# A change to a kernel

A Trainium2 kernel in raw Bass. Each change is traced through the code before it is run; then its result is given, and at the end why.

## The inputs

From the reference program:

~~~python
D_MODEL = 1024
BATCH = 1
SEQ = 256
DEPTH = 1
N_MEM = 256
D_MIX = D_MODEL
DN_HEADS = 4
DN_HEAD_DIM = 128
DN_WIDTH = DN_HEADS * DN_HEAD_DIM
CONV_WIDTH = 4
CHUNK = 64
S5_WIDTH = D_MIX - DN_WIDTH
S5_CH_PER_GROUP = 16
S5_GROUPS = S5_WIDTH // S5_CH_PER_GROUP
S5_STATE = 64
X_HEADS = 4
X_HEAD_DIM = D_MODEL // X_HEADS
D_FF = -(-8 * D_MODEL // (3 * 256)) * 256
EPS = 1e-6
OFF_Q = 0
OFF_K = OFF_Q + DN_WIDTH
OFF_V = OFF_K + DN_WIDTH
OFF_Z = OFF_V + DN_WIDTH
OFF_A = OFF_Z + DN_WIDTH
OFF_B = OFF_A + DN_HEADS
OFF_U = OFF_B + DN_HEADS
D_IN = OFF_U + S5_WIDTH
DEPTH_2 = 2
HEAD_DIM = 64
N_HEADS = D_MODEL // HEAD_DIM
N_SB_HEADS = N_HEADS // 2
N_MOBA_HEADS = N_HEADS - N_SB_HEADS
N_FOX_HEADS = N_HEADS
Q_BLOCK = 128
MOBA_BLOCK = 256
MOBA_TOPK = 3
ROPE_THETA = 10000.0
MEM_LEN = 256
XA_HEADS = 4
XA_HEAD_DIM = 64
XA_DIM = XA_HEADS * XA_HEAD_DIM
D_FF_2 = 2816
CONV_WIDTH_2 = 3
RMS_EPS = 1e-6
NEG_INF = -1e9
N_EVEN = (DEPTH_2 + 1) // 2
N_ODD = DEPTH_2 // 2
def setup_inputs(seed=0):
    out = dict(first_inputs(seed))
    for name, value in second_inputs(seed + 1).items():
        if name != "x":
            out[name + "_2"] = value
    return out
def setup_inputs(seed=0):
    import zlib
    import numpy as np
    out = dict(_drawn_inputs(seed))
    spreads = {}
    factors = {'norm_mix_g': 3.097,
     'dn_norm_g': 4.849,
     's5_a_re': 8.0,
     's5_a_im': 3.014,
     's5_b_re': 4.348,
     's5_b_im': 4.272,
     's5_c_re': 4.276,
     's5_c_im': 4.274,
     's5_log_dt': 3.15,
     's5_b_glu': 8.0,
     'norm_x_g': 8.0,
     'norm_mem_g': 8.0,
     'norm_ffn_g': 3.123,
     'norm_mix_g_2': 3.486,
     'norm_xa_g_2': 8.0,
     'norm_mem_g_2': 8.0,
     'norm_ffn_g_2': 2.951,
     'ffn_conv_b_2': 2.914,
     'final_norm_g_2': 2.791}
    for name, (base, spread) in spreads.items():
        noise = np.random.default_rng([zlib.crc32(name.encode()), seed]).standard_normal(out[name].shape)
        drawn = base * np.exp(spread * noise) if base else spread * noise
        out[name] = __import__('jax').numpy.asarray(drawn.astype(out[name].dtype))
    for name, factor in factors.items():
        out[name] = (out[name] * factor).astype(out[name].dtype)
    return out
~~~

## The kernel

This version passes the check below. Parts that the changes do not touch are left out, as marked.

~~~python
import itertools
from contextlib import ExitStack
import numpy as np
import concourse.bass as bass
from concourse import mybir
P = 128
T = 256
D = 1024
KD = D // P
TT = T // P
F32, F32R, BF16, I32 = mybir.dt.float32, mybir.dt.float32r, mybir.dt.bfloat16, mybir.dt.int32
ACT = mybir.ActivationFunctionType
# ... lines 13 to 15 left out
NF = 22
# ... lines 17 to 49 left out
SLOT = {x: s for s, x in enumerate(in_turn())}
ROW_OF = [ROW[name] + j for name, j in SLOT]
FIRST = {name: SLOT[name, 0] for name in ROW}
SHAPE = {name: (k, m) for name, _, k, m in LINEARS}
KIND = {name: kind for name, kind, _, _ in LINEARS}
STEPS = [(name, j) for name in ("w_in", "m_k1", "m_v1", "m_k0", "m_v0", "x_v", "x_k")
         for j in range(SHAPE[name][0] * SHAPE[name][1] // 8)]
ARG_AT = {4 + 3 * n: n for n in range(8)}
IN_AT = {5 + 3 * n: n for n in range(8)}
# ... lines 59 to 76 stand in the diff
ROPE_Q_AT = {2 * p + 1: p for p in range(4, 8)}
ROPE_K_AT = {2 * p + 2: p for p in range(4, 8)}
MOBA_SCORES_AT = {2 * p + 3: p for p in range(4, 8)}
# ... lines 80 to 89 left out
for _name, _w in [("g_mix", 8), ("g_x", 8), ("g_mem", 8), ("g_ffn", 8), ("g_fin", 8), ("g2_mix0", 8), ("g2_mix1", 8),
# ... lines 91 to 93 left out
                  ("dt_bias", 1), ("fox_b", 1),
# ... lines 95 to 145 left out
    def inc(self, label, *events, by=1):
        sem = self.sem(label)
        self.counts[label] += by
        for e in events:
            assert e not in self.events, e
            self.events[e] = (label, self.counts[label])
        return sem, by
    def at(self, event):
        if self.known is None:
            return self.sem("first_pass"), 1
        label, value = self.known[event]
        return self.sem(label), value
# ... lines 158 to 168 left out
def build(nc, io, known):
    with ExitStack() as ctx:
        sig = Signals(nc, ctx, known)
        inc, at, last = sig.inc, sig.at, sig.last
# ... lines 173 to 189 left out
        RC = sb("rstd_cols", [P, 3, TT])
        SQ = sb("squares", [P, 2, T])
        SMALL = sb("small", [P, 512])
        ONES_D = sb("ones_d", [P, P])
        MEM_SQ = sb("mem_squares", [P, 2, T])
# ... lines 195 to 197 left out
        bank = [PS[:, i, :] for i in range(8)]
# ... lines 199 to 207 left out
        def par(name, i=0, rows=slice(0, P), n=1):
            return PARS[rows, PAR[name] + i:PAR[name] + i + n]
# ... lines 210 to 214 left out
        eps_c, one_c, half_pi_c = con("eps", 1), con("one", 1), con("half_pi", 1)
# ... lines 216 to 236 left out
        CAX = area(8192, 16, 32)
# ... lines 238 to 241 left out
        ABBT = V1F[:, 0:1024].rearrange("p (a b c) -> p a b c", a=2, b=4)
        CARE, NCARE = (V1F[:, 1024 + 512 * i:1536 + 512 * i].rearrange("p (a b) -> p a b", a=16) for i in range(2))
        NCAIM = area(15360, 16, 32)
        LAG0 = area(15872, 4, 32)
# ... lines 246 to 249 left out
        BBT = area(17920, 2, 4, P)
# ... lines 251 to 264 left out
        GATE = sb("gates", [P, 2, T])
# ... lines 266 to 290 left out
        def _(sp):
            sp.dma_start(PARS[:], io["pars"]).then_inc(*inc("pars_landed", "pars", by=16))
            sp.dma_start(H[:], io["x"]).then_inc(*inc("x_landed", "x", by=16))
            for s in range(SLOTS):
# ... lines 295 to 301 left out
                if s == 5:
                    sp.dma_start(MEM1, io["mem1"]).then_inc(*inc("mem1_landed", "mem1", by=16))
                    sp.dma_start(MEM2, io["mem2"]).then_inc(*inc("mem2_landed", "mem2", by=16))
# ... lines 305 to 318 left out
        def _(pe):
# ... lines 320 to 408 left out
            def s5_turn():
# ... lines 410 to 416 left out
                ins.then_inc(*inc("s5_pe", "s5_turned"))
            def s5_lag0():
                pe.wait_ge(*at("s5_cneg"))
                for c, to in ((0, CRE), (1, CIM)):
                    for t in range(16):
                        q = 32 * (t % 4)
                        ins = mm(bank[5][q:q + 32, 32 * (t // 4):32 * (t // 4) + 32], BB[c][:, t, :], to[:, t, :],
                                 start=c == 0 and t < 4, stop=c == 1, tile_position=(0, q), skip_group_check=True)
                ins.then_inc(*inc("s5_pe", "s5_lag0_ps"))
            def s5_in(n):
                if n:
                    pe.wait_ge(*at(("s5_v", n - 1)))
                pe.wait_ge(*at("s5_bbt"))
                pe.wait_ge(*at(("u", n // 2)))
                for c in range(2):
                    for half, w in enumerate((ABBT, BBT)):
# ... lines 433 to 437 left out
                ins.then_inc(*inc("s5_pe", ("s5_bu", n)))
            def s5_out(g):
# ... lines 440 to 446 stand in the diff
                for t, q, _, _ in tiles:
                    mm(even[q:q + 32, :], LAG0[q:q + 32, g, :], U[q:q + 32, g, 0:P], start=True, stop=False,
                       tile_position=(q, q), skip_group_check=True)
                for i, (c, ca) in enumerate(((CRE, CARE), (NCRE, NCARE), (CIM, NCAIM), (CIM, NCAIM))):
# ... lines 451 to 504 left out
            def delta_y(l):
                pe.wait_ge(*at(("bk", min(l, 4))))
                if l:
                    pe.wait_ge(*at(("x", l)))
                b = take(("y", l))
                for n in range(8):
                    if l < 5:
                        for q, r in enumerate(BAND):
                            ins = mm(b[r, 32 * n:32 * n + 32], DTC[l % 3][r, n, :],
                                     XC[r, n, :] if l else con("ident32", 32, rows=r), start=True, stop=True,
                                     tile_position=(32 * q, 32 * q), skip_group_check=True)
                    elif l == 5:
                        for q in (0, 2):
                            ins = mm(b[BAND[q + 1], 32 * n:32 * n + 32], LT[BAND[q], n, 32 * q + 32:32 * q + 64],
                                     XC[BAND[q], n, :], start=True, stop=True, tile_position=(32 * q, 32 * q + 32),
                                     skip_group_check=True)
                    else:
                        ins = mm(b[64:128, 64 * n:64 * n + 64], LT[0:64, n, 64:128], X64[0:64, n, :], start=True,
                                 stop=True, tile_position=(0, 64), skip_group_check=True)
                ins.then_inc(*inc("delta_pe", ("y", l)))
# ... lines 525 to 583 left out
            def delta_on(i):
                pe.wait_ge(*at(("o_sq", i)))
                b = take(("on", i))
                mm(b[:, 0:T], con("ones_h", P), SQ[:, i % 2, :], start=True, stop=True).then_inc(
                    *inc("delta_pe", ("on", i)))
            def delta_vt():
                for half in range(2):
                    b = take(("vt", half))
# ... lines 592 to 594 left out
                    ins.then_inc(*inc("delta_pe", ("vt", half)))
                b = take("kt")
                for h in range(4):
                    ins = tp(b[:, h * P:(h + 1) * P], QKV[:, 4 + h, 0:P], ident)
                ins.then_inc(*inc("delta_pe", "kt"))
            for s, (name, j) in enumerate(STEPS):
# ... lines 601 to 607 stand in the diff
                                 stop=True, skip_group_check=True)
                    ins.then_inc(*inc("sums_done", ("sum", "mem2", KD - 1), ("sum", "mem1", KD - 1)))
                if s in OUT_AT:
                    s5_out(OUT_AT[s])
                middle = None
# ... lines 613 to 618 stand in the diff
                if s == KS_AT:
                    delta_ks()
                if s == VN1_AT:
                    delta_vn(1)
                if s == O1_AT:
                    delta_o1()
                for i in ON_AT.get(s, ()):
                    delta_on(i)
                if KIND[name] == "fm":
                    fm(name, j, x, lambda k: ("whole", ready, k), ahead_of={4: middle} if middle else ())
                else:
                    tok_slot(name, j, x, lambda k: ("whole", ready, k), middle=middle)
# ... lines 631 to 637 left out
                if s == 4:
                    s5_lag0()
                if s - 1 in L2_AT:
                    delta_l2(L2_AT[s - 1])
                if s == GATES_AT:
                    delta_gates()
                if s == BETA_AT:
# ... lines 645 to 662 stand in the diff
                    if name in ("m_o0", "m_o1") and m >= 2:
                        mean_square("f1" if name == "m_o0" else "f2", m - 2)
            residual("w_out", B, lambda k: ("mix_lo", "mix", k))
            HALF = (slice(0, 64), slice(64, 128))
# ... lines 667 to 676 left out
            def x_turn(h):
                pe.wait_ge(*at(("p", "xa", h)))
                for tt in range(TT):
                    for kt in range(TT):
                        ins = tp(bank[2 + h][:, kt * T + tt * P:kt * T + tt * P + P],
                                 XPROB[:, h % 2, tt, kt * P:(kt + 1) * P], ident)
# ... lines 683 to 929 left out
        def _(act):
            do = nc.scalar.activation
            done = [FIRST["x_v"]]
            def ahead(s):
                while done[0] <= min(s + SPLIT_SLOTS - 1, SLOTS - 1):
                    n = done[0]
                    act.wait_ge(*at(("w_raw", n)))
                    if not whole(n - SPLIT_SLOTS):
                        act.wait_ge(*at(("slot", n - SPLIT_SLOTS)))
                    do(WHI[:, n % SPLIT_SLOTS, :], RAW[:, n % RAW_SLOTS, :], ACT.Copy).then_inc(
                        *inc("w_hi_made", ("w_hi", n)))
                    done[0] += 1
# ... lines 942 to 945 left out
            def square(tag, m, src, ready, scale=1.0):
# ... lines 947 to 951 left out
                do(dst, src, ACT.Square, scale=scale).then_inc(*inc("squares", ("sq", tag, m)))
            def hi(tag, m, x, src, ready, after=None, key="a_hi"):
# ... lines 954 to 956 left out
                do(x[0][:, m, :], src, ACT.Copy).then_inc(*inc("input_hi", (key, tag, m)))
            def hi_gained(tag, m, x, src, g, ready):
                act.wait_ge(*at(ready))
                do(x[0][:, m, :], src, ACT.Copy, scale=par(g, m)).then_inc(*inc("input_hi", ("a_hi", tag, m)))
            def rstd(tag, dst, src=None, scale=1.0, rows=slice(0, P)):
                act.wait_ge(*at(("sum", tag, KD - 1)))
                do(dst, bank[2][:, 0:T] if src is None else src, ACT.Ln, bias=eps_c).then_inc(*inc("rstd", ("r_ln", tag)))
                act.wait_ge(*at(("r_ln", tag)))
                do(dst, dst, ACT.Exp, scale=-0.5).then_inc(*inc("rstd", ("r", tag)))
# ... lines 966 to 968 left out
            def s5_trig():
                act.wait_ge(*at("s5_turns"))
                do(SMALL[:, 96:112], SMALL[:, 80:96], ACT.Abs).then_inc(*inc("s5_act", "s5_abs"))
                do(SMALL[:, 112:128], SMALL[:, 80:96], ACT.Sin, scale=SIN_2PI)
                do(SMALL[:, 144:160], SMALL[:, 80:96], ACT.Sin, scale=SIN_2PI / 2)
                act.wait_ge(*at("s5_abs"))
                do(SMALL[:, 128:144], SMALL[:, 96:112], ACT.Sin, scale=-SIN_2PI, bias=par("half_pi")).then_inc(
                    *inc("s5_act", "s5_trig"))
            ln_exp()
            act.wait_ge(*at("pars"))
            do(SMALL[:, 0:16], par("log_dt", n=16), ACT.Exp).then_inc(*inc("s5_act", "s5_dt"))
            do(SMALL[0:4, 504:505], par("a_log", rows=slice(0, 4)), ACT.Exp).then_inc(*inc("s5_act", "exp_a_log"))
# ... lines 981 to 987 left out
            silu_set()
            act.wait_ge(*at("c_re"))
# ... lines 990 to 995 stand in the diff
            def s5_tables(n):
                er_, ei_ = TABLES[n % 2]
# ... lines 998 to 1000 left out
                do(ei_, TR, ACT.Sin, scale=SIN_2PI).then_inc(*inc("s5_act", ("s5_ei", n)))
                do(er_, TR, ACT.Abs).then_inc(*inc("s5_act", ("s5_eabs", n)))
                act.wait_ge(*at(("s5_eabs", n)))
                do(er_, er_, ACT.Sin, scale=-SIN_2PI, bias=half_pi_c).then_inc(*inc("s5_act", ("s5_e", n)))
            def conv_first(c):
                act.wait_ge(*at(("xs", c)))
                do(QKV[:, c, :], XS[:, c % 2, :], ACT.Copy, scale=par("conv_w", 36 + c)).then_inc(
# ... lines 1008 to 1011 left out
            def tok_out(name, nh, dst, i, tts=range(TT)):
                w = min(SHAPE[name][1], 4) * P
                for tt in tts:
                    act.wait_ge(*at((name, nh, tt)))
                    do(dst[:, tt, nh * w:(nh + 1) * w], acc((name, nh, tt))[:, 0:w], ACT.Copy,
                       scale=RC[:, i, tt:tt + 1]).then_inc(
                        *inc("tok_out", (name, "out", nh, tt), ("acc", (name, nh, tt))))
            turn = delta_banks(bank)
            def delta_l2_squares(i):
# ... lines 1021 to 1024 left out
                do(XS, QKV[:, 2 * i:2 * i + 2, :], ACT.Square).then_inc(*inc("delta_act", ("qk_sq", i)))
            def delta_l2_norm(i):
# ... lines 1027 to 1029 left out
                do(RN, turn[("l2", i)][0].rearrange("p (a b) -> p a b", a=2), ACT.Ln, bias=eps_c, scale=-1.0).then_inc(
                    *inc("delta_act", ("free", ("l2", i))))
                act.wait_ge(*last("delta_act"))
# ... lines 1033 to 1044 stand in the diff
                    act.wait_ge(*at(("dt_arg", half)))
                    do(DT[:, 4 * half:4 * half + 4, :], DT[:, 4 * half:4 * half + 4, :], ACT.Exp).then_inc(
                        *inc("delta_act", ("dt_exp", half)))
                    b = turn[("gb", half)][0].rearrange("p (a b) -> p a b", a=2)
                    do(E1[:, 2 * half:2 * half + 2, :], b[:, :, P:T], ACT.Exp).then_inc(
                        *inc("delta_act", ("free", ("gb", half))))
                act.wait_ge(*at("col_args"))
                do(SMALL[:, 436:444], SMALL[:, 436:444], ACT.Exp).then_inc(*inc("delta_act", "col_exps"))
            def delta_ys(l):
                b = turn[("y", l)][0]
                act.wait_ge(*at(("y", l)))
                if l < 6:
                    ins = do(YBC if l < 5 else Y5, b[:, 0:T].rearrange("p (a b) -> p a b", a=8), ACT.Copy)
                else:
                    ins = do(Y6[64:128, :, :], b[64:128, :].rearrange("p (a b) -> p a b", a=8), ACT.Copy)
                ins.then_inc(*inc("delta_act", ("ys", l), ("free", ("y", l))))
            def delta_s1():
                act.wait_ge(*at("s1"))
                do(S1, turn["s1"][0].rearrange("p (a b) -> p a b", a=4), ACT.Copy).then_inc(
                    *inc("delta_act", "s1s", ("free", "s1")))
            def delta_ot(c):
# ... lines 1066 to 1068 left out
                do(OT[:, :, c * P:(c + 1) * P], turn[("o", c)][0].rearrange("p (a b) -> p a b", a=4),
                   ACT.Copy).then_inc(*inc("delta_act", ("ot", c), ("free", ("o", c))))
            def delta_o_sq(i):
                if i >= 2:
                    act.wait_ge(*at(("on", i - 2)))
                act.wait_ge(*at(("ot", 1)))
                do(SQ[:, i % 2, :], OT[:, i, :], ACT.Square).then_inc(*inc("delta_act", ("o_sq", i)))
            def delta_on(i):
                act.wait_ge(*at(("on", i)))
                if i >= 2:
                    act.wait_ge(*at(("o_n", i - 2)))
                do(ORN[:, i % 2, :], turn[("on", i)][0][:, 0:T], ACT.Ln, bias=eps_c).then_inc(
                    *inc("delta_act", ("free", ("on", i))))
                act.wait_ge(*last("delta_act"))
                do(ORN[:, i % 2, :], ORN[:, i % 2, :], ACT.Exp, scale=-0.5).then_inc(*inc("delta_act", ("orn", i)))
            def delta_rhs():
                for half in range(2):
                    b = turn[("vt", half)][0]
                    act.wait_ge(*at(("vt", half)))
                    act.wait_ge(*at("cols_out"))
                    for i in range(4):
                        h, c = 2 * half + i // 2, i % 2
                        ins = do(RHS[:, 2 * h + c, :], b[:, i * P:(i + 1) * P], ACT.Copy,
                                 scale=SMALL[:, 420 + 8 * c + 4 + h:420 + 8 * c + 5 + h])
                    ins.then_inc(*inc("delta_act", ("rhs", half), ("free", ("vt", half))))
                act.wait_ge(*at("kt"))
                for h in range(4):
                    ins = do(KDEC[:, h, :], turn["kt"][0][:, h * P:(h + 1) * P], ACT.Copy,
                             scale=SMALL[:, 436 + h:437 + h])
                ins.then_inc(*inc("delta_act", "kdec", ("free", "kt")))
            def gained(tag, m, dst, src, g):
                act.wait_ge(*at(tag[0:4]))
                do(dst[:, m, :], src[:, m, :], ACT.Copy, scale=par(g, m)).then_inc(
                    *inc("mem_gained", ("whole", tag, m)))
            for s, (name, j) in enumerate(STEPS):
                if s in LEVEL_AT:
                    delta_ys(LEVEL_AT[s])
                if s == KS_AT:
                    delta_ot(0)
                if s == O1_AT:
                    delta_ot(1)
                    for i in range(2):
                        delta_o_sq(i)
                    ln_exp()
# ... lines 1113 to 1121 stand in the diff
                if 5 <= s < 17:
                    conv_first(s - 5)
                if 7 <= s < 19:
# ... lines 1125 to 1130 stand in the diff
                    m = MEM_SUMS_AT[s]
                    square("mem2", m, MEM2[:, m, :], "mem2")
                    square("mem1", m, MEM1[:, m, :], "mem1")
                if s in MEM2B_AT:
# ... lines 1135 to 1141 stand in the diff
                    silu_set()
                for m in MEM1_AT.get(s, ()):
                    act.wait_ge(*at("mem1"))
                    act.wait_ge(*at(("slot", FIRST["m_v1"] + 1)))
                    do(BH[:, m, :], MEM1[:, m, :], ACT.Copy, scale=par("g_mem", m)).then_inc(
# ... lines 1147 to 1149 left out
                    do(Z, Z, ACT.Silu).then_inc(*inc("conv_act", "silu_z"))
                if s == 26:
                    act.wait_ge(*at("ab"))
# ... lines 1153 to 1159 stand in the diff
                if s in L2_AT:
                    delta_l2_squares(L2_AT[s])
                if name in ("m_v0", "m_v1") and j == 1:
                    act.wait_ge(*at(("rc", "mem2")))
                    tok_out(name, 0, VM[:, int(name[3]), :, :], 2)
                if name == "x_v" and j % 4 == 3:
                    act.wait_ge(*at(("rc", "mem1")))
# ... lines 1167 to 1173 stand in the diff
                    do(YS, YS, ACT.Gelu_apprx_tanh).then_inc(*inc("delta_act", "gelu"))
                if 40 <= s < 44:
                    m = s - 40
                    hi("glu", m, A, YS[:, m, :], "gelu", after=("slot", FIRST["m_v0"] + 1), key="glu_hi")
            def glu_out(m):
                ahead(FIRST["glu"] + m // 2)
# ... lines 1180 to 1185 stand in the diff
                glu_out(m)
            for m in range(4):
                hi("mix", 4 + m, B, YS[:, m, :], ("y_g", m), key="mix_hi")
            def residual(name, tag, g):
                K, M = SHAPE[name]
                for m in range(KD):
                    ahead(FIRST[name] + (m * K + K - 1) // 8)
                    hi_gained(tag, m, A, H[:, m, :], g, ("h", tag, m))
                    square(tag, m, H[:, m, :], ("h", tag, m))
                ahead(FIRST[name] + K * M // 8)
                ln_exp()
                rstd(tag, R)
            def plain(name, K=8):
                for s in range(FIRST[name], FIRST[name] + K * SHAPE[name][1] // 8):
                    ahead(s)
            def exps(tag, h, key, o, dst, src):
                act.wait_ge(*at(("max", tag, key)))
                for tt in range(TT):
                    ins = do(dst[tt], src[tt], ACT.Exp, bias=SMALL[:, o + 2 * tt + h:o + 2 * tt + h + 1],
                             accum_out=SMALL[:, o + 4 + 2 * tt + h:o + 5 + 2 * tt + h])
                return ins
            def values_hi(tag, p, src, n=1):
                act.wait_ge(*at(("o", tag, p)))
                do(BH[:, p * n:(p + 1) * n, :], src, ACT.Copy).then_inc(*inc("values_hi", ("o_hi", tag, p)))
# ... lines 1210 to 1217 left out
            def x_turned(h):
# ... lines 1219 to 1221 left out
                do(XPROBT[:, h % 2, :, :], bank[2 + h].rearrange("p (a b) -> p a b", a=2), ACT.Copy).then_inc(
# ... lines 1223 to 1232 left out
            def pair_turned(tag, p):
# ... lines 1234 to 1237 left out
                do(turned[p], PS[:, b:b + 2, 0:384], ACT.Copy).then_inc(*inc("probs_turned", ("pt", tag, p)))
# ... lines 1239 to 1243 left out
            def memory_turned(tag, h):
                act.wait_ge(*at(("tp", tag, h)))
                do(MPROBT[h // 2][:, h % 2, :, :], bank[2 + h].rearrange("p (a b) -> p a b", a=2), ACT.Copy).then_inc(
# ... lines 1247 to 1273 left out
            def rope_angles():
                act.wait_ge(*at("rope_arg"))
                do(SIN, RT, ACT.Sin).then_inc(*inc("rope_act", "sin"))
                do(COS, RT, ACT.Abs).then_inc(*inc("rope_act"))
                act.wait_ge(*last("rope_act"))
                do(COS, COS, ACT.Sin, scale=-1.0, bias=half_pi_c).then_inc(*inc("rope_act", "cos"))
            def ffn(name, tag, tag_next, g_next, conv=None):
                silu_set()
                s = FIRST[name]
                for f in range(NF + 1):
                    if f < NF:
                        for g in range(2):
                            ahead(s)
                            s += 1
                            if conv is not None:
# ... lines 1289 to 1291 left out
                                do(FC[:, 2 * (f % 2) + g, :], FS[:, 2 * (f % 3) + g, :], ACT.Identity,
                                   scale=par(f"cw{conv}", 88 + g * NF + f), bias=par(f"cb{conv}", g * NF + f)).then_inc(
# ... lines 1294 to 1300 left out
                    if f < NF:
# ... lines 1302 to 1306 left out
                        do(BH[:, f % 3, :], FA[:, f % 2, :], ACT.Copy).then_inc(*inc("ffn_act_hi", ("act_hi", tag, f)))
# ... lines 1308 to 1321 left out
            do(MR2, MR2, ACT.Ln, bias=eps_c).then_inc(*inc("rstd", "mx0_ln"))
            act.wait_ge(*at("mx0_ln"))
            do(MR2, MR2, ACT.Exp, scale=-0.5).then_inc(*inc("rstd", "mx0_second"))
            def sb_logs(p):
# ... lines 1326 to 1329 left out
                do(a, PS[:, b:b + 2, 0:384], ACT.Abs).then_inc(*inc("sb_act"))
                act.wait_ge(*last("sb_act"))
                do(a, a, ACT.Exp, scale=-1.0).then_inc(*inc("sb_act"))
                act.wait_ge(*last("sb_act"))
                do(a, a, ACT.Ln, bias=one_c).then_inc(*inc("sb_act", ("sb_ln", p)))
            def sb_weights(p):
                act.wait_ge(*at(("sb_arg", p)))
                do(SBA[p % 2], SBA[p % 2], ACT.Exp).then_inc(*inc("sb_act", ("sb_a", p)))
# ... lines 1338 to 1364 left out
            do(CK[0:96, :], CQ[0:96, :], ACT.Abs).then_inc(*inc("rope_act"))
            act.wait_ge(*last("rope_act"))
            do(CK[0:96, :], CK[0:96, :], ACT.Exp, scale=-1.0).then_inc(*inc("rope_act"))
            act.wait_ge(*last("rope_act"))
            do(CK[0:96, :], CK[0:96, :], ACT.Ln, bias=one_c[0:96, :]).then_inc(*inc("rope_act", "fox_ln"))
# ... lines 1370 to 1389 left out
        def _(dve):
            v = nc.vector
            done = [FIRST["x_v"]]
            def ahead(s):
                while done[0] <= min(s + SPLIT_SLOTS - 1, SLOTS - 1):
                    n = done[0]
                    if not lo_on_pool(n):
                        dve.wait_ge(*at(("w_hi", n)))
                        v.tensor_tensor(WLO[:, n % SPLIT_SLOTS, :], RAW[:, n % RAW_SLOTS, :],
                                        WHI[:, n % SPLIT_SLOTS, :].bitcast(F32), ALU.subtract).then_inc(
                            *inc("w_lo_made", ("w_lo", n)))
                    done[0] += 1
# ... lines 1402 to 1404 left out
            def lo_gained(tag, m, x, src, g):
                dve.wait_ge(*at(("a_hi", tag, m)))
                v.scalar_tensor_tensor(x[1][:, m, :], src, par(g, m), x[0][:, m, :].bitcast(F32),
                                       ALU.mult, ALU.subtract).then_inc(*inc("input_lo", ("a_lo", tag, m)))
            def lo(tag, m, x, src, key=("a_hi", "a_lo")):
                dve.wait_ge(*at((key[0], tag, m)))
                v.tensor_tensor(x[1][:, m, :], src, x[0][:, m, :].bitcast(F32), ALU.subtract).then_inc(
                    *inc("input_lo", (key[1], tag, m)))
            v.memset(ONES_D[:], 1.0 / D).then_inc(*inc("vector_step", "ones"))
# ... lines 1414 to 1419 left out
            v.reciprocal(den, den).then_inc(*inc("vector_step", "s5_den"))
            v.tensor_tensor(par("g_both", n=8), par("g_fin", n=8), par("g2_mix0", n=8), ALU.mult)
            v.scalar_tensor_tensor(G_FIN2, par("g_fin", n=8), 1.0 / D, par("g_fin", n=8), ALU.mult, ALU.mult)
            dve.wait_ge(*at("x"))
            for m in range(KD):
                v.tensor_scalar(XG[:, m, :], H[:, m, :], par("g_mix", m), None, ALU.mult).then_inc(
# ... lines 1426 to 1429 left out
            def s5_inputs():
# ... lines 1431 to 1437 left out
                step(v.tensor_tensor(BBX[1], BRE, wide(ci), ALU.mult), label="s5_vec")
                v.tensor_tensor(BB[0], BB[0], BBX[0], ALU.subtract)
                step(v.tensor_tensor(BB[1], BB[1], BBX[1], ALU.add), "s5_bb", label="s5_vec")
            def s5_inputs_before():
                v.tensor_tensor(ABB[0], BB[0], wide(a_real), ALU.mult)
                v.tensor_tensor(ABX[0], BB[1], wide(a_imag), ALU.mult)
                v.tensor_tensor(ABB[1], BB[1], wide(a_real), ALU.mult)
# ... lines 1445 to 1456 stand in the diff
                v.tensor_tensor(CARE, CRE, wide(a_real), ALU.mult)
                step(v.tensor_tensor(CAX, CIM, wide(a_imag), ALU.mult), label="s5_vec")
# ... lines 1459 to 1468 stand in the diff
                for j in range(2):
                    ins = v.tensor_scalar(TI[:, j, :], even_times, turns[:, 2 * n + j:2 * n + j + 1], ROUND,
                                          ALU.mult, ALU.add)
                step(ins, label="s5_vec")
                step(v.tensor_scalar(TI, TI, ROUND, None, ALU.subtract), label="s5_vec")
                for j in range(2):
                    ins = v.scalar_tensor_tensor(TR[:, j, :], even_times, turns[:, 2 * n + j:2 * n + j + 1],
                                                 TI[:, j, :], ALU.mult, ALU.subtract)
                ins.then_inc(*inc("s5_vec", ("s5_arg", n)))
            def s5_scan(n):
# ... lines 1479 to 1485 left out
                else:
                    dve.wait_ge(*at("s5_lag0_ps"))
# ... lines 1488 to 1492 left out
                step(v.tensor_tensor(vi_, vi_, TI, ALU.subtract), label="s5_vec")
# ... lines 1494 to 1497 left out
                ins.then_inc(*inc("s5_vec", ("s5_z", n)))
            def s5_back(n):
                er_, ei_ = TABLES[n % 2]
                vr_, vi_ = TURNED[n % 2]
                dve.wait_ge(*at(("s5_z", n)))
# ... lines 1503 to 1506 left out
                ins.then_inc(*inc("s5_vec", ("s5_x", n)))
            def s5_y(g):
                dve.wait_ge(*at(("s5_c", g)))
                halves = lambda x: x.rearrange("p (t k) -> p t k", t=2)
                v.scalar_tensor_tensor(YS[:, g, :].rearrange("p (k t) -> p t k", t=2), halves(U[:, g, :]),
                                       par("s5_d", g), halves(bank[2][:, T:2 * T]), ALU.mult, ALU.add).then_inc(*inc("s5_vec", ("s5_y", g)))
# ... lines 1513 to 1522 left out
            def w_in_out(m):
                dve.wait_ge(*at(("w_in", m)))
                t = ("w_in", m)
                if m < 4:
                    dst, ev = U[:, m, :], ("u", m)
                elif m < 16:
                    dst, ev = XS[:, m % 2, :], ("xs", m - 4)
                elif m < 20:
                    dst, ev = Z[:, m - 16, :], ("z", m - 16)
                if 6 <= m < 16:
                    dve.wait_ge(*at(("conv", m - 6)))
                if m < 4:
                    even_odd = lambda x: x.rearrange("p (k t) -> p t k", t=2)
                    v.tensor_tensor(dst.rearrange("p (t k) -> p t k", t=2), even_odd(acc(t)[:, 0:T]), even_odd(R[:]),
                                    ALU.mult).then_inc(*inc("w_in_out", ev, ("acc", t)))
                elif m < 20:
                    v.tensor_tensor(dst, acc(t)[:, 0:T], R[:], ALU.mult).then_inc(*inc("w_in_out", ev, ("acc", t)))
                else:
                    v.tensor_tensor(GATE[0:4, 0, :], acc(t)[0:4, 0:T], R[0:4, :], ALU.mult)
                    v.tensor_tensor(GATE[32:36, 1, :], acc(t)[32:36, 0:T], R[32:36, :], ALU.mult).then_inc(
                        *inc("w_in_out", "ab", ("acc", t)))
# ... lines 1544 to 1547 left out
            def scaled(name, m, dst, r, scale=1.0):
                t = (name, m)
                dve.wait_ge(*at((name, m)))
                v.scalar_tensor_tensor(dst, acc(t)[:, 0:T], scale, r, ALU.mult, ALU.mult).then_inc(
# ... lines 1552 to 1556 left out
                v.scalar_tensor_tensor(QKV[:, 2 * i:2 * i + 2, :], QKV[:, 2 * i:2 * i + 2, :],
                                       P ** -0.5 if i < 2 else 1.0, RN, ALU.mult, ALU.mult).then_inc(
                    *inc("delta_vec", ("qk_n", i)))
# ... lines 1560 to 1566 stand in the diff
                step(v.tensor_tensor(GATE[0:4, 0, :], GATE[0:4, 0, :], sp_, ALU.add))
                step(v.tensor_scalar(sp_, GATE[0:4, 0, :], SMALL[0:4, 504:505], -1.0, ALU.mult, ALU.mult))
# ... lines 1569 to 1575 stand in the diff
                    dve.wait_ge(*at(name))
                    step(v.tensor_copy(COL.rearrange("p (c x) -> p c x", c=2)[:, :, 4 * i:4 * i + 4],
                                       turn[name][0][:, 0:8].rearrange("p (c x) -> p c x", c=2)),
                         ("free", name), *(["cols_out"] if i else []))
                for half in range(2):
                    dve.wait_ge(*at(("gb", half)))
                    for i in range(4):
                        h, c = 2 * half + i // 2, i % 2
                        ins = v.tensor_scalar(DT[:, 4 * half + i, :],
                                              turn[("gb", half)][0][:, (h % 2) * T + c * P:(h % 2) * T + (c + 1) * P],
                                              COL[:, 8 * c + h:8 * c + h + 1], 0.0, ALU.subtract, ALU.min)
                    g_last = turn[("gb", half)][0].rearrange("p (a b) -> p a b", a=2)[:, :, P - 1]
                    v.tensor_tensor(SMALL[:, 436 + 2 * half:438 + 2 * half], g_last, COL[:, 2 * half:2 * half + 2],
                                    ALU.subtract).then_inc(*inc("delta_vec", ("dt_arg", half)))
# ... lines 1590 to 1594 left out
            def delta_decays():
                for half in range(2):
                    hs = slice(4 * half, 4 * half + 4)
# ... lines 1598 to 1624 left out
            def delta_first():
                dve.wait_ge(*at(("bk", 0)))
                v.tensor_tensor(XTC, id32, DTC[0], ALU.subtract).then_inc(*inc("delta_vec", ("xt", 0)))
                dve.wait_ge(*at(("y", 0)))
                v.tensor_tensor(XC, id32, eight(("y", 0)), ALU.subtract).then_inc(
# ... lines 1630 to 1674 left out
            def delta_o_norm(i):
                dve.wait_ge(*at(("orn", i)))
                step(v.scalar_tensor_tensor(OT[:, i, :], OT[:, i, :], par("dn_g"), ORN[:, i % 2, :], ALU.mult,
                                            ALU.mult), ("o_n", i), label="delta_vec")
                v.tensor_tensor(OT[:, i, :], OT[:, i, :], Z[:, i, :], ALU.mult).then_inc(
                    *inc("delta_vec", ("o_n2", i)))
            for s, (name, j) in enumerate(STEPS):
# ... lines 1682 to 1684 left out
                if s == KS_AT:
                    delta_rhs1()
                if s == VN1_AT:
                    delta_vns(1)
                    dve.wait_ge(*at("silu_z"))
                for i in ON_AT.get(s, ()):
                    delta_o_norm(i)
                if s in LEVEL_AT:
                    delta_x(LEVEL_AT[s])
                    if LEVEL_AT[s] <= 2:
                        couple(LEVEL_AT[s] + 2)
                ahead(s)
                for m in MEM1_AT.get(s, ()):
                    dve.wait_ge(*at(("a_hi", "mem1", m)))
                    v.scalar_tensor_tensor(BL[:, m, :], MEM1[:, m, :], par("g_mem", m), BH[:, m, :].bitcast(F32),
                                           ALU.mult, ALU.subtract).then_inc(*inc("input_lo", ("whole", "mem1", m)))
                if 6 <= s < 18:
                    conv(s - 6)
                if s in ARG_AT:
                    s5_arg(ARG_AT[s])
                if s in SCAN_AT:
# ... lines 1706 to 1717 stand in the diff
                if s == 1:
# ... lines 1719 to 1728 stand in the diff
                    s5_y(Y_AT[s])
                if s - 1 in L2_AT:
                    delta_norm(L2_AT[s - 1])
                if s == GATES_AT - 1:
                    delta_gate_rows()
                if s == GATES_AT:
                    delta_cols()
                if s == GATES_AT + 1:
                    delta_decays()
                if s == KK_AT:
# ... lines 1739 to 1741 left out
                        couple(l)
                if s == Y0_AT:
# ... lines 1744 to 1749 stand in the diff
                v.tensor_tensor(YS[:, m, :], YS[:, m, :], SG[:, m, :], ALU.mult).then_inc(
                    *inc("delta_vec", ("y_g", m)))
# ... lines 1752 to 1757 left out
            def square_sum(tag, m):
                if m and tag in SUMMED:
# ... lines 1760 to 1762 left out
                    v.tensor_tensor(SS, SS, SQ[:, sq_slot(tag, m), :], ALU.add).then_inc(
                        *inc("squares_summed", ("ssq", tag, m)))
            def residual(name, tag, g):
                K, M = SHAPE[name]
                for m in range(KD):
                    ahead(FIRST[name] + (m * K + K - 1) // 8)
                    t = (name, m)
                    dve.wait_ge(*at((name, m)))
                    step(v.tensor_tensor(H[:, m, :], H[:, m, :], acc(t)[:, 0:T], ALU.add),
# ... lines 1772 to 1777 left out
            def values_lo(tag, p, src, n=1):
                dve.wait_ge(*at(("o_hi", tag, p)))
                s = slice(p * n, (p + 1) * n)
                v.tensor_tensor(BL[:, s, :], src, BH[:, s, :].bitcast(F32), ALU.subtract).then_inc(
# ... lines 1782 to 1784 left out
            def head_max(tag, key, b, o, e):
                dve.wait_ge(*at(("s", tag, key)))
                to = SMALL[:, o + e:o + e + 3].rearrange("p (a b) -> p a b", b=1)[:, 0:3:2, 0]
                v.tensor_reduce(to, b.rearrange("p (a b) -> p a b", a=2), AX.X, ALU.max, negate=True).then_inc(
# ... lines 1789 to 1860 left out
            def ffn(name, tag, tag_next, g_next, conv=None):
# ... lines 1862 to 1864 left out
                for f in range(NF + 1):
                    if f < NF:
                        for g in range(2):
# ... lines 1868 to 1876 left out
                            if conv is not None:
# ... lines 1878 to 1881 left out
                                v.scalar_tensor_tensor(c[:, 2:T], x[:, 0:T - 2], par(f"cw{conv}", g * NF + f),
                                                       c[:, 2:T], ALU.mult, ALU.add).then_inc(
# ... lines 1884 to 1900 left out
                    if f < NF:
                        dve.wait_ge(*at(("act_hi", tag, f)))
                        v.tensor_tensor(BL[:, f % 3, :], FA[:, f % 2, :], BH[:, f % 3, :].bitcast(F32),
                                        ALU.subtract).then_inc(*inc("ffn_act_lo", ("act_lo", tag, f)))
# ... lines 1905 to 1933 left out
            def rope(name, p):
# ... lines 1935 to 1942 left out
                v.tensor_tensor(x, x, POSF, ALU.add).then_inc(*inc("rope_vec", ("roped", name, p)))
# ... lines 1944 to 1952 left out
            def sb_arg(p):
                b = pair_banks(p)[0]
                dve.wait_ge(*at(("sb_cum", p)))
                v.scalar_tensor_tensor(SBA[p % 2], PS[:, b:b + 2, 0:384], 0.0,
                                       sb_neg.unsqueeze(1).to_broadcast([P, 2, 384]), ALU.min, ALU.add).then_inc(
# ... lines 1958 to 2048 left out
        def _(pool):
# ... lines 2050 to 2100 left out
            def lo_part(n):
                if lo_on_pool(n):
                    pool.wait_ge(*at(("w_hi", n)))
                    g.tensor_tensor(WLO[:, n % SPLIT_SLOTS, :], RAW[:, n % RAW_SLOTS, :],
                                    WHI[:, n % SPLIT_SLOTS, :].bitcast(F32), ALU.subtract).then_inc(
                        *inc("w_lo_pool", ("w_lo", n)))
            for m in range(1, KD):
                for i, tag in enumerate(("mem2", "mem1")):
# ... lines 2109 to 2111 left out
                    g.tensor_tensor(MEM_SQ[:, i, :], MEM_SQ[:, i, :], SQ[:, sq_slot(tag, m), :], ALU.add).then_inc(
# ... lines 2113 to 2116 left out
            for n in range(FIRST["x_v"], SLOTS):
                lo_part(n)
        return sig.events
def delta_banks(bank):
# ... lines 2121 to 2132 stand in the diff
    for i, s in enumerate(steps):
        b = (5, 6, 7)[i % 3] if i < 4 else (6, 7, 3, 4, 5)[(i - 4) % 5]
        turn[s] = (bank[b], last_in.get(b))
# ... lines 2136 to 2197 left out
def kernel(**inputs):
# ... lines 2199 to 2201 left out
    w_in = a["w_in"][0]
# ... lines 2203 to 2225 left out
    def put(name, x, rows=P):
# ... lines 2227 to 2273 left out
~~~

## The check

Each version is built for the chip and then run in the instruction-level simulator with its race detector on. The run must end, and the outputs must be finite and agree with the reference within bounds. A version can fail by a data race, a semaphore race, a deadlock, NaN or inf, wrong values, a read of memory that it has not written, or a refusal by the build. The simulator fills memory that was never written with NaN and refuses most reads of bytes that still belong to an earlier tile. The race detector takes semaphore waits and drains, with what follows from them, as order. Queue order serves between TensorE's matmuls and transposes, except in the row-tile case below; on another engine it does not order a compute instruction's write after an earlier compute instruction's read, whatever the distance. It also counts as data races, when nothing orders them, two engines on one PSUM bank and 32-partition quadrant, reads included; two matmuls from different row tiles of one tiling mode into one bank and quadrant; and two Pool instructions in which different Q7 cores both read or both write the same 16 partitions, the cores being counted from each operand's start partition. A wait on an engine's compute instruction covers its earlier compute instructions. Most reads of SBUF or PSUM bytes last written under another tensor's name are refused, padding included.

## Change 1, to the kernel above

~~~diff
--- before.py
+++ after.py
@@ -59,18 +59,18 @@
 SCAN_AT = {6 + 3 * n: n for n in range(8)}
 TABLES_AT = {5 + 3 * n: n for n in range(8)}
 BACK_AT = {7 + 3 * n: n for n in range(8)}
-OUT_AT = {11 + 6 * g: g for g in range(4)}
-Y_AT = {12 + 6 * g: g for g in range(4)}
+OUT_AT = {13: 0, 18: 1, 24: 2, 29: 3}
+Y_AT = {14: 0, 19: 1, 25: 2, 30: 3}
 L2_AT = {25 + i: i for i in range(4)}
-GATES_AT, BETA_AT, KK_AT, Y0_AT = 29, 30, 31, 32
-LEVEL_AT = {33 + i: i + 1 for i in range(6)}
-VT_AT = 34
-VN0_AT, KS_AT, VN1_AT, O1_AT = 39, 40, 41, 42
-ON_AT = {43: (0, 1), 44: (2, 3)}
+GATES_AT, BETA_AT, KK_AT, Y0_AT = 29, 30, 31, 33
+LEVEL_AT = {34 + i: i + 1 for i in range(6)}
+VT_AT = 32
+VN0_AT, KS_AT, VN1_AT, O1_AT = 40, 41, 42, 43
+ON_AT = {44: (0, 1)}
 MEM2B_AT = {6 + m: m for m in range(KD)}
 MEM2A_AT = {14 + m: m for m in range(KD)}
 MEM1_AT = {25 + i: range(2 * i, 2 * i + 2) for i in range(4)}
-MEM_SUMS_AT = {6 + m: m for m in range(KD)}
+MEM_SUMS_AT = {11 + m: m for m in range(KD)}
 SB_SCORES_AT = {2 * p + 2: p for p in range(4)}
 SB_CUM_AT = {2 * p + 4: p for p in range(4)}
 SB_VALUES_AT = {2 * p + 5: p for p in range(4)}
@@ -440,7 +440,7 @@
                 if g:
                     pe.wait_ge(*at(("s5_y", g - 1)))
                 pe.wait_ge(*at(("s5_x", 2 * g + 1)))
-                for e in ("s5_ncre", "s5_ncare", "s5_lag0"):
+                for e in ("s5_ncre", "s5_ncare", "s5_ncaim", "s5_lag0"):
                     pe.wait_ge(*at(e))
                 tiles = [(4 * g + i, 32 * i, PRODUCTS[i // 2], i % 2) for i in range(4)]
                 even, odd = (bank[2][:, T + P * i:T + P * (i + 1)] for i in range(2))
@@ -601,7 +601,7 @@
                 x, ready = {"w_in": (XG, "x"), "m_k1": (MEM2B, "mem2b"), "m_v1": (MEM2B, "mem2b"),
                             "m_k0": (MEM2, "mem2a"), "m_v0": (MEM2, "mem2a"), "x_v": (B, "mem1"),
                             "x_k": (B, "mem1")}[name]
-                if s == 15:
+                if s == 20:
                     for i, tag in enumerate(("mem2", "mem1")):
                         pe.wait_ge(*at(("ssq", tag, KD - 1)))
                         ins = mm(bank[5][:, i * T:(i + 1) * T], ONES_D[:], MEM_SQ[:, i, :], start=i == 0,
@@ -613,6 +613,8 @@
                 if s in LEVEL_AT:
                     delta_y(LEVEL_AT[s])
                     middle = lambda: delta_p(LEVEL_AT[s])
+                if s == Y0_AT:
+                    middle = lambda: delta_y(0)
                 if s == VN0_AT:
                     delta_vn(0)
                     middle = delta_s1
@@ -645,18 +647,18 @@
                     delta_betas()
                 if s == KK_AT:
                     delta_kk()
-                if s == 17:
+                if s == 22:
                     rstd_cols("mem2", MR2, bank[6])
                     rstd_cols("mem1", MR1, bank[7])
                 if s in IN_AT:
                     s5_in(IN_AT[s])
-                if s == Y0_AT:
-                    delta_y(0)
                 if s == VT_AT:
                     delta_vt()
             glu = lambda m: fm("glu", m, A, lambda k: ("glu_lo", "glu", k))
             for m in range(4):
                 glu(m)
+                if m < 2:
+                    delta_on(2 + m)
             def residual(name, x, x_ready, ahead_of=()):
                 for m in range(KD):
                     fm(name, m, x, x_ready, ahead_of=ahead_of if m == 0 else ())
@@ -990,6 +992,15 @@
             do(NCRE, CRE, ACT.Copy, scale=-1.0).then_inc(*inc("s5_act", "s5_ncre"))
             act.wait_ge(*at("c_im"))
             do(CIM, CIM, ACT.Copy, scale=-1.0).then_inc(*inc("s5_act", "s5_cneg"))
+            def s5_channel_major():
+                act.wait_ge(*at("s5_turned"))
+                for first, to in ((3, BBT), (6, ABBT)):
+                    for c in range(2):
+                        ins = do(to[:, c, :, :], bank[first + c][:, :].rearrange("p (a b) -> p a b", a=4), ACT.Copy)
+                ins.then_inc(*inc("s5_act", "s5_bbt"))
+            def s5_lag0():
+                act.wait_ge(*at("s5_lag0_ps"))
+                do(LAG0, bank[5][:, 0:P].rearrange("p (a b) -> p a b", a=4), ACT.Copy).then_inc(*inc("s5_act", "s5_lag0"))
             def s5_ncare():
                 act.wait_ge(*at("s5_care"))
                 do(NCARE, CARE, ACT.Copy, scale=-1.0).then_inc(*inc("s5_act", "s5_ncare"))
@@ -1033,12 +1044,12 @@
                 do(RN, RN, ACT.Exp, scale=-0.5).then_inc(*inc("delta_act", ("rn", i)))
             def delta_gate_rows():
                 act.wait_ge(*at("ab"))
-                do(SMALL[0:4, 160:416], GATE[0:4, 0, :], ACT.Abs, bias=par("dt_bias", rows=slice(0, 4))).then_inc(
+                do(MEM_SQ[0:4, 0, :], GATE[0:4, 0, :], ACT.Abs, bias=par("dt_bias", rows=slice(0, 4))).then_inc(
                     *inc("delta_act"))
                 act.wait_ge(*last("delta_act"))
-                do(SMALL[0:4, 160:416], SMALL[0:4, 160:416], ACT.Exp, scale=-1.0).then_inc(*inc("delta_act"))
+                do(MEM_SQ[0:4, 0, :], MEM_SQ[0:4, 0, :], ACT.Exp, scale=-1.0).then_inc(*inc("delta_act"))
                 act.wait_ge(*last("delta_act"))
-                do(SMALL[0:4, 160:416], SMALL[0:4, 160:416], ACT.Ln, bias=one_c[0:4, :]).then_inc(
+                do(MEM_SQ[0:4, 0, :], MEM_SQ[0:4, 0, :], ACT.Ln, bias=one_c[0:4, :]).then_inc(
                     *inc("delta_act", "softplus_ln"))
             def delta_exps():
                 for half in range(2):
@@ -1113,9 +1124,7 @@
                 if s in ON_AT:
                     for i in ON_AT[s]:
                         delta_on(i)
-                    if s + 1 in ON_AT:
-                        for i in ON_AT[s + 1]:
-                            delta_o_sq(i)
+                        delta_o_sq(i + 2)
                 ahead(s)
                 if s == VN0_AT:
                     delta_s1()
@@ -1125,6 +1134,10 @@
                     conv_silu(s - 7)
                 if s in TABLES_AT:
                     s5_tables(TABLES_AT[s])
+                if s == 4:
+                    s5_channel_major()
+                if s == 5:
+                    s5_lag0()
                 if s == 6:
                     s5_ncare()
                 if s in MEM_SUMS_AT:
@@ -1135,7 +1148,7 @@
                     gained("mem2b", MEM2B_AT[s], MEM2B, MEM2, "g2_mem1")
                 if s in MEM2A_AT:
                     gained("mem2a", MEM2A_AT[s], MEM2, MEM2, "g2_mem0")
-                if s == 15:
+                if s == 20:
                     ln_exp()
                     rstd("mem2", MR2, bank[5][:, 0:T])
                     rstd("mem1", MR1, bank[5][:, T:2 * T])
@@ -1153,7 +1166,6 @@
                     do(GATE[32:36, 1, :], GATE[32:36, 1, :], ACT.Sigmoid).then_inc(*inc("delta_act", "beta_rows"))
                     ln_exp()
                 if s == 27:
-                    act.wait_ge(*at(("s5_z", 7)))
                     delta_gate_rows()
                 if s - 1 in L2_AT:
                     delta_l2_norm(L2_AT[s - 1])
@@ -1167,7 +1179,7 @@
                     tok_out(name, j // 4, V1, 1)
                 if s == GATES_AT + 1:
                     delta_exps()
-                if s == VT_AT:
+                if s == VT_AT + 1:
                     delta_rhs()
                 if s == 37:
                     act.wait_ge(*at(("s5_y", 3)))
@@ -1180,6 +1192,8 @@
                 act.wait_ge(*at(("glu", m)))
                 do(SG[:, m, :], acc(("glu", m))[:, 0:T], ACT.Sigmoid,
                    bias=par("b_glu", m)).then_inc(*inc("delta_act", ("sg", m), ("acc", ("glu", m))))
+            for i in (2, 3):
+                delta_on(i)
             for m in range(4):
                 hi("mix", m, B, OT[:, m, :], ("o_n2", m), after=("slot", FIRST["x_k"] + 7), key="mix_hi")
             for m in range(4):
@@ -1445,12 +1459,6 @@
                 step(v.tensor_tensor(ABX[1], BB[0], wide(a_imag), ALU.mult), label="s5_vec")
                 v.tensor_tensor(ABB[0], ABB[0], ABX[0], ALU.subtract)
                 step(v.tensor_tensor(ABB[1], ABB[1], ABX[1], ALU.add), "s5_abb", label="s5_vec")
-            def s5_channel_major():
-                dve.wait_ge(*at("s5_turned"))
-                for first, to in ((3, BBT), (6, ABBT)):
-                    for c in range(2):
-                        ins = v.tensor_copy(to[:, c, :, :], bank[first + c][:, :].rearrange("p (a b) -> p a b", a=4))
-                ins.then_inc(*inc("vector_step", "s5_bbt"))
             def s5_outputs():
                 dve.wait_ge(*at("c_re"))
                 dve.wait_ge(*at("s5_cneg"))
@@ -1459,10 +1467,7 @@
                 step(v.tensor_tensor(CARE, CARE, CAX, ALU.add), "s5_care", label="s5_vec")
                 v.tensor_tensor(NCAIM, CIM, wide(a_real), ALU.mult)
                 step(v.tensor_tensor(CAX, CRE, wide(a_imag), ALU.mult), label="s5_vec")
-                v.tensor_tensor(NCAIM, NCAIM, CAX, ALU.subtract)
-                dve.wait_ge(*at("s5_lag0_ps"))
-                v.tensor_copy(LAG0, bank[5][:, 0:P].rearrange("p (a b) -> p a b", a=4)).then_inc(
-                    *inc("s5_vec", "s5_lag0"))
+                v.tensor_tensor(NCAIM, NCAIM, CAX, ALU.subtract).then_inc(*inc("s5_vec", "s5_ncaim"))
             even_times = con("trow", T).rearrange("p (k t) -> p t k", t=2)[:, 0, :]
             def s5_arg(n):
                 dve.wait_ge(*at(("s5_e", n - 1) if n else "s5_abb"))
@@ -1560,7 +1565,7 @@
             COL = SMALL[:, 420:436]
             def delta_gate_rows():
                 dve.wait_ge(*at("softplus_ln"))
-                sp_ = SMALL[0:4, 160:416]
+                sp_ = MEM_SQ[0:4, 0, :]
                 dve.wait_ge(*at("exp_a_log"))
                 step(v.tensor_scalar(GATE[0:4, 0, :], GATE[0:4, 0, :], par("dt_bias", rows=slice(0, 4)), 0.0,
                                      ALU.add, ALU.max))
@@ -1569,7 +1574,7 @@
                 for c in range(2):
                     s = slice(c * P, (c + 1) * P)
                     ins = v.tensor_tensor_scan(GATE[0:4, 0, s], one_c[0:4, :].to_broadcast([4, P]),
-                                               SMALL[0:4, 160 + c * P:160 + (c + 1) * P], 0.0, ALU.mult, ALU.add)
+                                               MEM_SQ[0:4, 0, c * P:(c + 1) * P], 0.0, ALU.mult, ALU.add)
                 ins.then_inc(*inc("vector_step", "g_rows"))
             def delta_cols():
                 for i, name in enumerate(("g_cols", "b_cols")):
@@ -1706,12 +1711,9 @@
                     s5_scan(SCAN_AT[s])
                 if s in BACK_AT:
                     s5_back(BACK_AT[s])
-                if s == 4:
-                    w_in_out(4)
-                    s5_channel_major()
                 if s == 5:
                     s5_outputs()
-                if name == "w_in" and s != 4:
+                if name == "w_in":
                     w_in_out(j)
                 if s == 0:
                     s5_inputs()
@@ -1719,10 +1721,11 @@
                     s5_inputs_before()
                 if name in ("m_k0", "m_k1"):
                     l = int(name[3])
+                    dve.wait_ge(*at(("r", "mem2")))
                     scaled(name, j, KM[:, l, j, :], MR2[:])
                 if name == "x_k":
                     scaled("x_k", j, K1[:, j, :], MR1[:])
-                if s == 17:
+                if s == 22:
                     cols("mem2", 2, bank[6])
                     cols("mem1", 1, bank[7])
                 if s in Y_AT:
@@ -1744,6 +1747,9 @@
                     delta_first()
                 if 40 <= s < 44:
                     lo("glu", s - 40, A, YS[:, s - 40, :], ("glu_hi", "glu_lo"))
+            ahead(FIRST["glu"])
+            for i in (2, 3):
+                delta_o_norm(i)
             ahead(FIRST["glu"] + 1)
             def glu_gate(m):
                 dve.wait_ge(*at(("sg", m)))
@@ -2121,12 +2127,9 @@
     steps = [("l2", i) for i in range(4)] + [("gb", 0), ("gb", 1), "g_cols", "b_cols", ("bb", 0), ("bb", 1)]
     for half in range(2):
         steps += [("kk", half), ("qk", half)]
-    steps.append(("y", 0))
-    for s in sorted(LEVEL_AT):
-        l = LEVEL_AT[s]
+    steps += [("vt", 0), ("vt", 1), "kt", ("y", 0)]
+    for l in range(1, 7):
         steps += [("y", l), ("p2", l), ("p1", l)] if l < 6 else [("y", l), ("p1", l)]
-        if s == VT_AT:
-            steps += [("vt", 0), ("vt", 1), "kt"]
     steps += [("vn", 0), "s1", "ks", ("o", 0), ("vn", 1), ("o", 1)]
     steps += [("on", i) for i in range(4)]
     turn, last_in = {}, {}
~~~

### Trace

1. Hunks in order.
 - Schedule tables: OUT_AT, Y_AT, Y0_AT, LEVEL_AT, VT_AT, VN0..O1 and MEM_SUMS_AT move; ON_AT becomes `{44: (0, 1)}`.
 - PE: `s5_out` also waits `s5_ncaim`; the mem sums go to s=20 (bank 5), `rstd_cols` to s=22 (banks 6, 7); `delta_y(0)` becomes a `middle` at s=33; `delta_on(2)` and `delta_on(3)` follow glu(0) and glu(1).
 - ACT: gains the copies into BBT, ABBT, LAG0; softplus scratch moves from SMALL to MEM_SQ; `delta_o_sq(i + 2)` joins `delta_on(i)`; `rstd` at s=20; the `s5_z` wait goes; `delta_rhs` at s=33; `delta_on(2)` and `delta_on(3)` come before `hi("mix", ...)`.
 - DVE: loses those copies; MEM_SQ scratch; an `("r", "mem2")` wait; `cols` at s=22; after the loop `ahead(FIRST["glu"])`, then `delta_o_norm(2)` and `(3)`.
 - `delta_banks`: vt and kt come before `("y", 0)`.

2. Step numbers. w_in takes s=0..20 (m=20 yields "ab"), m_k1 21-22, m_v1 23-24, m_k0 25-26, m_v0 27-28, x_v 29-36, x_k 37-44, going by the m range and the `FIRST["x_k"] + 7` in the code. So ON_AT's 44 is the last step and glu's first slot follows at 45.

3. S5 outputs. Does each `s5_out(g)` come after its `s5_x`? Backs run at 7+3n, so n=1 at 10, n=3 at 16, n=5 at 22, n=7 at 28; outs are at 13, 18, 24, 29. PE waits `("s5_x", 2 * g + 1)`, and `("s5_y", g - 1)` guards bank 2's upper half. Y at 14, 19, 25, 30 follows each out. No cycle here.

4. Copies on ACT. `act.wait_ge(*at("s5_turned"))` precedes reads of banks 3, 4, 6, 7, and PE's `s5_in` waits `s5_bbt` before reusing anything. LAG0 reads bank 5's 128 columns after `s5_lag0_ps`; the 16 products fill 4 row strips by 4 blocks of 32, all written. A ScalarE PSUM read into SBUF is legal. NCAIM now has its own event, and `s5_out` waits for it.

5. One lost wait: DVE no longer waits `s5_turned` before `s5_outputs` at s=5 writes `CAX = area(8192, 16, 32)`. Would that overwrite something the turn still reads? The addresses of ABB and BB, and the place where `s5_turn()` is called, are in omitted lines. This remains open and is not counted as a fault.

6. Mem sums. `square("mem2", m, ...)` runs at 11+m and `gained("mem2a", ...)` overwrites MEM2[m] at 14+m, three steps later. For m=0 the overwrite is at s=14, after square 3; for m=7 at s=21, after `rstd` at s=20 has waited for the sums. The waits inside `square` are omitted, but the sums' chain through Pool covers the end. The sums sit in bank 5 at s=20; LAG0's ACT read at s=5 precedes the ACT squares whose `ssq` PE waits for.

7. MR2. m_k1 at s=21 reads `MR2[:]` before `cols` at 22, and the new `dve.wait_ge(*at(("r", "mem2")))` closes that. Bank 7, read by DVE's `cols("mem1", ...)` at 22, is next written by l2(2) at s=28; PE has by then waited `("s5_v", 6)` in `s5_in(7)` at s=26, issued on DVE at s=24. Ordered.

8. MEM_SQ as scratch. ACT writes it at s=27; its own `rstd` at s=20 waited `("sum", tag, KD - 1)`, which covers PE's reads and through `ssq` the Pool writes. DVE reads it after `softplus_ln`. The scan's SBUF inputs both start at partition 0. Dropping the `s5_z` wait goes with leaving SMALL[160:416].

9. Bank turns. Indices: bb 8-9, kk/qk 10-13, vt 14-15, kt 16, y0 17. y0 gets (17-4)%5=3, bank 4, last held by index 12. PE issues kk at 31, vt at 32, y0 inside 33, y1 at 34: the same order as the list. p2 of level 1 (index 19) takes bank 6 from vt 0, freed by `delta_rhs` at ACT s=33. No cycle.

10. SQ and ORN. At s=44 ACT runs on(0), o_sq(2), on(1), o_sq(3). `o_sq(2)` waits `("on", 0)`, so PE has read SQ[0]. `delta_on(2)` on ACT waits `("o_n", 0)` from DVE at s=44. Good.

11. The end of the loop needs a closer look: can ACT, DVE and PE all advance? PE: glu(0), on(2), glu(1), on(3), glu(2). ACT: on(2), on(3), `hi("mix", m, B, OT[:, m, :], ("o_n2", m), ...)` for m=0..3, and only then `glu_out(m)`, whose first line is `ahead(FIRST["glu"] + m // 2)`. DVE: `ahead(FIRST["glu"])`, then `delta_o_norm(2)`, `delta_o_norm(3)`.

12. Numbers, with S = SPLIT_SLOTS. ACT's `ahead(44)` makes w_hi up to 44+S-1 = 43+S. DVE's `ahead(45)` goes on to n = 44+S, and for a slot not on Pool it does `dve.wait_ge(*at(("w_hi", n)))`. w_hi(44+S) is made by ACT only in `ahead(45)`, that is in `glu_out(0)`. Before it ACT needs `("o_n2", 2)`, which DVE gives only in `delta_o_norm(2)`, after its `ahead(45)`. So DVE waits for w_hi(44+S), ACT waits for o_n2(2), and neither moves.

13. Does anything break this cycle? The visible `delta_on` and the `hi` call contain no `ahead`, and S cancels out. Before the change all four `delta_o_norm` calls stood in the step loop, before any `ahead(45)`, so ACT's mix copies could finish. The one escape is `if not lo_on_pool(n):`. If slot 44+S belongs to Pool, DVE only counts it and goes on. That function's body is omitted.

14. Were the escape taken, the remainder holds: PE glu(2) needs glu(0)'s accumulator from `glu_out(0)`, after o_n2(3), after on(3), which is issued before glu(2).

15. Weighing. The strongest finding is the ACT–DVE cycle over w_hi(44+S) and o_n2(2), certain on every schedule unless that one slot is split on Pool. Below it stands the open question of `CAX` without the `s5_turned` wait, a possible race. The forecast is a deadlock, with real doubt because of the hidden `lo_on_pool`.

Verdict before the run: it deadlocks (chance of passing: 36 in 100).

### Result

The version deadlocked.

~~~text
DeadlockException: Deadlock detected!
simulate(): machine quiescent with 29 timeline(s) still parked — deadlock:
  core 0 I-11587: parked on SemWait { wait: SyncWait { sync_type: semaphore, id: 140, ant_name: Some("delta_vec"), wait_mode: sem_ge_imm, wait_value: Some(46), wait_reg: None }, receive_overhead_ns: 4 }
  core 0 I-14366: parked on SemWait { wait: SyncWait { sync_type: semaphore, id: 138, ant_name: Some("w_hi_made"), wait_mode: sem_ge_imm, wait_value: Some(19), wait_reg: None }, receive_overhead_ns: 7 }
  core 0 I-162: parked on SemWait { wait: SyncWait { sync_type: semaphore, id: 116, ant_name: Some("w_lo_made"), wait_mode: sem_ge_imm, wait_value: Some(18), wait_reg: None }, receive_overhead_ns: 0 }
[cut]
~~~

## Trying a fix

Step 12 found this. The wait for `w_hi_made` 19 is w_hi(47), counting from slot 29 in DVE's new `ahead(FIRST["glu"])`, so S is 3; `delta_vec` 46 is likely ACT's o_n2 wait. The `w_lo_made` 18 waiter is unnamed; the message is cut. Both norms must precede that split.

~~~diff
--- before.py
+++ after.py
@@ -1748,5 +1748,4 @@
                 if 40 <= s < 44:
                     lo("glu", s - 40, A, YS[:, s - 40, :], ("glu_hi", "glu_lo"))
-            ahead(FIRST["glu"])
             for i in (2, 3):
                 delta_o_norm(i)
~~~

DVE now reaches both norms after `ahead(44)`, which with S at 3 already covers slots 45 and 46, all that glu needs. ACT then gets o_n2, copies the mix inputs and makes w_hi(47) in `glu_out(0)`; the remaining `ahead(FIRST["glu"] + 1)` takes up slot 47 afterwards. No semaphore count or space grows. The remaining risk is a race that the deadlock hid, chiefly `CAX` without the `s5_turned` wait, or a bank held by a left-out line. Chance of passing: 80 in 100.

The patched version passed the check.

The pass confirms that the ACT–DVE cycle is gone and that no race hid behind it in the simulator; the patched version was not run on a chip. The patch cures the fault. It gives up DVE's split of slot 47 ahead of the last two norms. "Both norms must precede that split" is too strong: ACT could instead make w_hi(47) before it waits for o_n2(2). The reading of `delta_vec` 46 rests on left-out lines.

## Why change 1 failed

The deciding rule is in the code: each in-order stream waits for an increment that the other has placed after its own wait. In the kernel before the change all four `delta_o_norm` calls stood inside the step loop, ahead of DVE's first look-ahead after it, `ahead(FIRST["glu"] + 1)`. The Trainium skill's debugging page lists unsatisfiable semaphore waits as a cause of hangs, so a chip would hang too (not run).

The trace in hindsight. The forecast was right, and steps 11 and 12 decided it; both hold.

Step 13 left `lo_on_pool` open because its body is omitted; the deadlock shows that the escape did not save the run. Step 5 left open whether `CAX` is written while the turn is still read; the patched version has those same lines and passed, so the checker finds no race there, and for a chip it is not run. Steps 5 and 6 rested partly on left-out lines.

To carry over. When work moves out of a step loop on two engines that share a look-ahead, compare how far each engine's `ahead` has got at every cross-engine wait. If the producer waits on the consumer, the consumer must not look ahead past what the producer makes before that wait until it has issued the work that the wait needs; after that it may.
